# A change to a kernel

A Trainium2 kernel in raw Bass. Each change is traced through the code before it is run; then its result is given, and at the end why.

## The inputs

From the reference program:

~~~python
D_MODEL = 1024
BATCH = 1
SEQ = 256
DEPTH = 2
N_MIXERS = 2
DN_HEADS = 8
DN_HEAD_DIM = 128
DN_DIM = DN_HEADS * DN_HEAD_DIM
DN_CONV = 4
DN_CHUNK = 64
DN_IN = 4 * DN_DIM + 2 * DN_HEADS
MB_HEADS = 8
MB_HEAD_DIM = D_MODEL // MB_HEADS
MB_DIM = MB_HEADS * MB_HEAD_DIM
MB_BLOCK = 256
MB_TOPK = 3
MB_QCHUNK = 16
D_FF = 4 * D_MODEL
RMS_EPS = 1e-6
N_DN_LAYERS = (DEPTH + 1) // 2
N_MB_LAYERS = DEPTH // 2
DEPTH_2 = 1
CHUNK = 64
Q_BLOCK = 128
MEM_LEN = 256
HEAD_DIM = 64
BR_W = 512
N_BRANCH = 4
A_HEADS = BR_W // (2 * HEAD_DIM)
F_HEADS = BR_W // HEAD_DIM
CONV_W = BR_W
CONV_K = 31
SC_W = BR_W
SC_K = 3
IN_COLS = 3 * BR_W + (3 * BR_W + F_HEADS) + 2 * CONV_W + 3 * SC_W
X_HEADS = 4
X_HEAD_DIM = 128
X_W = X_HEADS * X_HEAD_DIM
D_FF_2 = 2816
FFN_K = 3
EPS = 1e-6
_drawn_inputs = setup_inputs
def setup_inputs(seed=0):
    out = dict(first_inputs(seed))
    for name, value in second_inputs(seed + 1).items():
        if name != "x":
            out[name + "_2"] = value
    return out
def setup_inputs(seed=0):
    import zlib
    import numpy as np
    out = dict(_drawn_inputs(seed))
    spreads = {}
    factors = {'dn_out_norm_g': 3.51,
     'b_fgt_2': 33.992,
     'lam_q1_2': 7.963,
     'lam_k1_2': 5.698,
     'lam_k2_2': 5.034,
     'diff_norm_2': 2.888,
     'b_glu_2': 8.0,
     'conv_dw_b_2': 4.078,
     'conv_ln_g_2': 2.929,
     'conv_ln_b_2': 8.0,
     'b_gate_2': 8.0,
     'ffn_dw_b_2': 3.634,
     'mlp_norm_g': 2.805}
    for name, (base, spread) in spreads.items():
        noise = np.random.default_rng([zlib.crc32(name.encode()), seed]).standard_normal(out[name].shape)
        drawn = base * np.exp(spread * noise) if base else spread * noise
        out[name] = __import__('jax').numpy.asarray(drawn.astype(out[name].dtype))
    for name, factor in factors.items():
        out[name] = (out[name] * factor).astype(out[name].dtype)
    return out
~~~

## The kernel

This version passes the check below. Parts that the changes do not touch are left out, as marked.

~~~python
from contextlib import ExitStack
import concourse.bass as bass
from concourse import mybir
F32 = mybir.dt.float32
F32R = mybir.dt.float32r
I32 = mybir.dt.int32
ALU = mybir.AluOpType
ACT = mybir.ActivationFunctionType
AX = mybir.AxisListType.X
P = 128
T = 256
NT = T // P
D = 1024
KT = D // P
# ... lines 15 to 19 left out
EPS = 1e-6
class Mark:
    def __init__(self, sem, value, step=0):
        self.sem, self.value, self.step = sem, value, step
# ... lines 24 to 26 left out
class Signal:
    def __init__(self, sem):
        self.sem, self.count = sem, 0
    def next(self):
        self.count += 1
        return Mark(self.sem, self.count)
    def many(self, n):
        return [self.next() for _ in range(n)]
    def loop(self, iterations, n):
        out = [Mark(self.sem, self.count + k + 1, n) for k in range(n)]
        self.count += n * iterations
        return out
class Use:
    def __init__(self, bank, n, step=0):
        self.bank, self.n, self.step, self.ps = bank, n, step, bank.ps
        self.filled, self.freed = bank.filled, bank.freed
# ... lines 43 to 47 left out
        self.ps, self.filled, self.freed, self.count = ps, filled, freed, 0
    def use(self):
        self.count += 1
        return Use(self, self.count - 1)
# ... lines 52 to 57 left out
        self.sem, self.n = sem, 0
# ... lines 59 to 61 left out
class Part:
    def __init__(self, pe=None, act=None, dve=None, pool=None, acc=None, ready=None, parts=None,
                 uba=None, uss=None, squares=None, on_d=None, y=None, pe_cum=None, dve_cum=None,
                 uc=None, last=None, pe_turn=None, act_copy=None):
        self.pe, self.act, self.dve, self.pool = pe, act, dve, pool
        self.acc, self.ready, self.parts = acc, ready, parts
        self.uba, self.uss, self.squares, self.on_d, self.y = uba, uss, squares, on_d, y
        self.pe_cum, self.dve_cum, self.uc, self.last = pe_cum, dve_cum, uc, last
        self.pe_turn, self.act_copy = pe_turn, act_copy
class Block:
    def __init__(self, U, use=None, dst=None, tokens=False, scale=1.0, uses=None):
        self.U, self.use, self.dst, self.tokens, self.scale, self.uses = U, use, dst, tokens, scale, uses
# ... lines 74 to 86 left out
        self.exp, self.turned, self.squares, self.y_hi = exp, turned, squares, y_hi
        self.max, self.normalise, self.scaled, self.y_lo = max, normalise, scaled, y_lo
        self.root = root
def build(nc, A, out):
    ctx = ExitStack()
    with ctx:
        def sb(name, shape, dt=F32, c=ctx):
            return c.enter_context(nc.sbuf_tensor(name, shape, dt))
        def sem(name):
            return ctx.enter_context(nc.semaphore(name))
# ... lines 97 to 99 left out
        xhi = sb("xhi", [P, KT, T], F32R)
        xlo = sb("xlo", [P, KT, T], F32R)
# ... lines 102 to 108 left out
        ones = sb("ones", [P, P])
        nones = sb("nones", [P, P])
        upper = sb("upper", [P, P])
# ... lines 112 to 116 left out
        sm = sb("sm", [P, 256])
# ... lines 118 to 126 left out
        for b in range(8):
            ps = ctx.enter_context(nc.psum_tensor(f"bank{b}", [P, 512], F32))
            banks.append(Bank(ps, sem(f"filled{b}"), sem(f"freed{b}")))
        G, O = banks[:4], banks[4:]
# ... lines 131 to 141 left out
        norm_kinds = [[Signal(sem(f"{kind}_{what}")) for what in ("sums", "means", "roots")]
# ... lines 143 to 182 left out
        def load(sp, U, src, n=0, i=0):
# ... lines 184 to 190 left out
        def split_hi(act, U, n=0, i=0):
            V = U + AHEAD
            if not n and V >= total_units:
                return
            s = V % RING
            r = V % RAW
            act.wait_ge(raw_in[r], 16 * (V // RAW + 1) + (16 * (n // RAW) * i if n else 0))
            if V >= RING:
                act.wait_ge(unit_begun, at_unit(V - RING + 2, n, i))
            nc.scalar.activation(whi[:, s, :], raw[:, r, :], ACT.Copy).then_inc(hi_ready, 1)
        def split_lo(dve, U, n=0, i=0):
            V = U + AHEAD
            if not n and V >= total_units:
                return
            s = V % RING
            dve.wait_ge(hi_ready, at_unit(V + 1, n, i))
            nc.vector.tensor_tensor(wlo[:, s, :], raw[:, V % RAW, :], f32(whi[:, s, :]),
                                    ALU.subtract).then_inc(lo_ready, 1)
# ... lines 209 to 222 left out
        def narrow_copy(act, use, n):
            act.wait_ge(use.filled, use.n + 1)
            nc.scalar.activation(head_rows[0:n, 0:T], use.ps[0:n, 0:T], ACT.Copy).then_inc(use.freed, 1)
# ... lines 226 to 234 left out
        def gemm_features(pe, U, use, ahi, alo, n=0, i=0, kts=KT, wk0=0, begins=True, norm=None):
            s = U % RING
            pe.wait_ge(lo_ready, at_unit(U + 1, n, i))
            if use.n:
                pe.wait_ge(use.freed, use.at(i))
            wh, wl = wview(whi, s, KT), wview(wlo, s, KT)
            order = [(f, k) for f in range(2) for k in range(kts)]
            if norm:
                order = [(f, k) for half in range(2) for f in range(2) for k in range(4 * half, 4 * half + 4)]
            for f, k in order:
                if norm and f == 0 and k % 4 == 0:
                    for use_ in (norm.parts[k // 4], norm.parts[2 + k // 4]):
                        pe.wait_ge(use_.freed, use_.n + 1)
                fs = slice(f * P, (f + 1) * P)
                ins = mm3(pe, use.ps[:, f * T:(f + 1) * T], wh[:, wk0 + k, fs], wl[:, wk0 + k, fs],
                          ahi[:, k, :], alo[:, k, :], f == 0 and k == 0,
                          f == 1 and k == kts - 1, begins and f == 0 and k == 0)
            ins.then_inc(use.filled, 1)
        def features_part(pe, U, use, ahi, alo, first, last):
            s = U % RING
            if first == 0:
                pe.wait_ge(lo_ready, U + 1)
                if use.n:
                    pe.wait_ge(use.freed, use.n)
            wh, wl = wview(whi, s, KT), wview(wlo, s, KT)
            for n in range(first, last):
                f, k = n // KT, n % KT
                fs = slice(f * P, (f + 1) * P)
                ins = mm3(pe, use.ps[:, f * T:(f + 1) * T], wh[:, k, fs], wl[:, k, fs], ahi[:, k, :], alo[:, k, :],
                          n == 0, n == 2 * KT - 1, n == 0)
            if last == 2 * KT:
                ins.then_inc(use.filled, 1)
# ... lines 267 to 279 left out
        def gemm_rows(pe, U, uses, ahi, alo, first=False, last=False, n=0, i=0):
# ... lines 281 to 285 left out
            for k, t in order:
                ts = slice(t * P, (t + 1) * P)
                for c in range(2):
                    cs = slice(c * 512, (c + 1) * 512)
# ... lines 290 to 297 left out
        def gemm_rows_by_tile(pe, Us, uses, operands, ready, first=False, between=None):
            for t in range(NT):
                ts = slice(t * P, (t + 1) * P)
                for n, U in enumerate(Us):
# ... lines 302 to 308 left out
                    for k in range(2):
                        for c in range(2):
                            cs = slice(c * 512, (c + 1) * 512)
# ... lines 312 to 324 left out
        mhalf = sb("mhalf", [P, 32])
# ... lines 326 to 414 left out
        def transposed_norm(src, g_ap, src_ready, dst_hi, dst_lo):
# ... lines 416 to 450 left out
            def act_part(act, q):
                act.wait_ge(uses[q].filled, uses[q].n + 1)
                nc.scalar.activation(part(dst_hi, q), ps4(q), ACT.Copy).then_inc(hi[q].sem, 1)
# ... lines 454 to 469 left out
        def add_rows(uses):
            def dve_tile(dve, t):
                for c in range(2):
                    use = uses[2 * t + c]
                    dve.wait_ge(use.filled, use.n + 1)
                    hs = h[:, t, c * 512:(c + 1) * 512]
                    nc.vector.tensor_tensor(hs, use.ps[:, :], hs, ALU.add).then_inc(use.freed, 1)
# ... lines 477 to 550 left out
        def dve_hand_over(dve, add, norm, last, kv=None):
# ... lines 552 to 671 left out
        HN = 8
        qkv = extra[:, 96:96 + 6144].rearrange("p (f t) -> p f t", f=24)
        zt = common[:, 0:2048].rearrange("p (f t) -> p f t", f=8)
        sq = common[:, 2048:6144].rearrange("p (f t) -> p f t", f=16)
# ... lines 676 to 695 left out
        beta, gg, gcum, egc = (sm[:, 32 + 16 * j:48 + 16 * j].rearrange("p (t n) -> p t n", t=2) for j in range(4))
        rsq = sm[:, 96:128]
        rq, rk = (rsq[:, 16 * j:16 * j + 16].rearrange("p (t n) -> p t n", t=2) for j in range(2))
        tmp = [sm[:, 128 + 16 * j:144 + 16 * j].rearrange("p (t n) -> p t n", t=2) for j in range(5)]
        nbk, nbek, kdec = (sm[:, 208 + 16 * j:224 + 16 * j].rearrange("p (t n) -> p t n", t=2) for j in range(3))
        sso, fo = (smo[:, 16 * j:16 * j + 16].rearrange("p (t n) -> p t n", t=2) for j in range(2))
        msn = smo[:, 32:64]
        def deltanet_in(norm):
            W = A["dn_w_in"][0]
# ... lines 705 to 721 stand in the diff
                        narrow_product(pe, una)
                    elif u == 2:
                        narrow_turn(pe, una, uba, 16)
# ... lines 725 to 746 stand in the diff
                                                     ACT.Silu).then_inc(silus[u].sem, 1)
            def act_square(act, u):
                act.wait_ge(silus[u].sem, silus[u].value)
                s2 = slice(2 * u, 2 * u + 2)
                nc.scalar.activation(sq[:, s2, :], qkv[:, s2, :], ACT.Square).then_inc(squares[u].sem, 1)
            def act_in(act):
                for u in range(12):
                    split_hi(act, units[u])
# ... lines 755 to 776 left out
                    if u >= 8:
# ... lines 778 to 780 left out
                        for hd in range(4):
                            n = 4 * (c // 2) + hd
# ... lines 783 to 789 stand in the diff
            def dve_scalars(dve, u):
                if u == 3:
                    dve.wait_ge(uba.filled, uba.n + 1)
                    nc.vector.tensor_copy(sm[:, 0:32], uba.ps[:, 0:32]).then_inc(uba.freed, 1)
                    dve.wait_ge(uba.freed, uba.n + 1)
                    link(dve, nc.vector.tensor_tensor(tmp[1], ba[:, :, 8:16], bc3(dtb, 2), ALU.add))
                    link(dve, nc.vector.tensor_scalar(tmp[2], tmp[1], -1.0, None, ALU.mult))
                    link(dve, nc.vector.tensor_tensor(tmp[2], tmp[2], tmp[1], ALU.max))
                    nc.vector.tensor_scalar(tmp[1], tmp[1], 0.0, None, ALU.max).then_inc(z_d.sem, 1)
                elif u == 5:
# ... lines 800 to 806 left out
                    link(dve, nc.vector.tensor_tensor(tmp[2], tmp[2], tmp[0], ALU.subtract))
                    link(dve, nc.vector.tensor_tensor(tmp[1], tmp[1], tmp[2], ALU.add))
                elif u == 7:
                    dve.wait_ge(l1.sem, l1.value)
                    link(dve, nc.vector.tensor_tensor(tmp[1], tmp[1], tmp[4], ALU.add))
                    dve.wait_ge(al.sem, al.value)
                    link(dve, nc.vector.tensor_tensor(tmp[1], tmp[1], bc3(alog, 2), ALU.mult))
# ... lines 814 to 827 stand in the diff
                    dve.wait_ge(first_tap[u].sem, first_tap[u].value)
                    for j in (2, 1, 0):
                        for f in range(2):
# ... lines 831 to 838 left out
                                ins.then_inc(uses[u].freed, 1)
                            else:
# ... lines 841 to 849 stand in the diff
            act.wait_ge(b.use.filled, b.use.n + 1)
# ... lines 851 to 878 stand in the diff
            z_silu = Signal(sem("dn_z_silu")).next()
            o_ss, o_ms, o_rt = (Signal(sem(n_)).many(2) for n_ in ("dn_o_squares", "dn_o_means", "dn_o_roots"))
            on_d = [Signal(sem(f"dn_on{g}")).many(2) for g in range(2)]
            y_hi, y_lo = ([Signal(sem(f"dn_y_{w}{g}")).many(2) for g in range(2)] for w in ("hi", "lo"))
            q_d = Signal(sem("dn_qs")).many(2)
# ... lines 884 to 896 left out
            def four(pe, use, lhs, rhs):
                free(pe, use)
                for hd in range(4):
                    ins = pe.matmul(blk(use, hd), lhs(hd), rhs(hd), start=(hd == 0), stop=(hd == 3),
                                    skip_group_check=True)
# ... lines 902 to 907 left out
            def pe_z(pe, j, a, b):
                features_part(pe, z[j].U, z[j].use, xhi, xlo, a, b)
            def pe_decays(pe, c):
# ... lines 911 to 919 stand in the diff
                free(pe, uRB[c])
                pe.matmul(uRB[c].ps[:, :], ones[:, :], flat(dgb[c]), start=True, stop=True).then_inc(uRB[c].filled, 1)
            def pe_turn_first(pe, c):
                pe.wait_ge(b_done[c].sem, b_done[c].value)
                turn_four(pe, uT[c], lambda hd: xt[c][:, hd, :])
# ... lines 925 to 950 stand in the diff
                    for c in range(4):
                        use = lv[s - 1][c][2] if s else uT[c]
# ... lines 953 to 961 left out
            def pe_output(pe):
# ... lines 963 to 991 left out
                for g in range(2):
                    pe_z(pe, 3, 10 * g, 10 + 6 * g)
                    for pr in range(2):
                        pe.wait_ge(on_d[g][pr].sem, on_d[g][pr].value)
# ... lines 996 to 1000 left out
                        ins.then_inc(uY[g][pr].filled, 1)
# ... lines 1002 to 1005 left out
            def act_exp(act, c):
                act.wait_ge(uD[c].filled, uD[c].n + 1)
                if c >= 2:
                    act.wait_ge(uG[c - 2].freed, uG[c - 2].n + 1)
                nc.scalar.activation(flat(dk[c % 2]), uD[c].ps[:, :], ACT.Exp).then_inc(uD[c].freed, 1)
            def act_keys(act, c):
                g, t = CH[c]
                act.wait_ge(nbk_d.sem, nbk_d.value)
                for hd in range(4):
                    n = 4 * g + hd
                    ins = nc.scalar.activation(dgb[c][:, hd, :], ident[:, :], ACT.Copy, scale=nbk[:, t, n:n + 1])
                ins.then_inc(keys_spread[c].sem, 1)
            def act_ident(act, c):
                act.wait_ge(uG[c].freed, uG[c].n + 1)
                nc.scalar.activation(xt[c], bc3(ident[:, :], 4), ACT.Copy).then_inc(ident_in[c].sem, 1)
            def act_turned(act, c, use):
                act.wait_ge(use.filled, use.n + 1)
# ... lines 1023 to 1030 stand in the diff
                act_exp(act, 2)
# ... lines 1032 to 1046 stand in the diff
                    for c in range(4):
                        use = lv[s][c][0]
                        act.wait_ge(use.filled, use.n + 1)
                        nc.scalar.activation(flat(yb[c]), use.ps[:, :], ACT.Copy).then_inc(use.freed, 1)
                    if s < 2:
                        split_hi(act, z[s].U)
                    elif s == 2:
# ... lines 1054 to 1059 stand in the diff
            def act_copy(act, dst, use):
                act.wait_ge(use.filled, use.n + 1)
                nc.scalar.activation(flat(dst), use.ps[:, :], ACT.Copy).then_inc(use.freed, 1)
            def act_output_squares(act, g, t):
                for hd in range(4):
                    n = 4 * g + hd
                    ins = nc.scalar.activation(trash[g][t][:, hd, :], on[g][t][:, hd, :], ACT.Square,
                                               scale=rq[:, t, n:n + 1], accum_out=sso[:, t, n:n + 1])
# ... lines 1068 to 1073 stand in the diff
                        n = 4 * g + hd
                        ins = nc.scalar.activation(kd[g][:, hd, :], blk(uK[g], hd), ACT.Copy,
                                                   scale=kdec[:, 0, n:n + 1])
                    ins.then_inc(uK[g].freed, 1)
                for g in range(2):
                    act_copy(act, uu[g][0], uU0[g])
                for g in range(2):
                    act_copy(act, st[g], uS[g])
                    act_copy(act, on[g][0], uO0[g])
                act.wait_ge(uO0[0].freed, uO0[0].n + 1)
                act_output_squares(act, 0, 0)
                for g in range(2):
# ... lines 1086 to 1102 stand in the diff
                act_levels(act)
                act_output(act)
            parts = [[(hhi[:, pr], hlo[:, pr]) for pr in range(2)],
                     [(xhi[:, 2 * pr:2 * pr + 2, :], xlo[:, 2 * pr:2 * pr + 2, :]) for pr in range(2)]]
            def ytmp(g, pr):
                return yt[g][:, 512 * pr:512 * pr + 512].rearrange("p (f t) -> p f t", f=2)
            def link(dve, ins):
# ... lines 1110 to 1117 stand in the diff
                dve.wait_ge(egc_a.sem, egc_a.value)
                nc.vector.tensor_tensor(nbek, nbk, egc, ALU.mult).then_inc(dve_self.sem, dve_self.add(1))
            def dve_matrices(dve, c):
                g, t = CH[c]
                dve.wait_ge(uD[c].freed, uD[c].n + 1)
                for hd in range(4):
                    n = 4 * g + hd
                    nc.vector.scalar_tensor_tensor(dk[c % 2][:, hd, :], dk[c % 2][:, hd, :], rk[:, t, n:n + 1], upper[:, :],
# ... lines 1126 to 1133 left out
            def dve_first(dve, c):
                dve.wait_ge(uG[c].freed, uG[c].n + 1)
                dve.wait_ge(uRB[c].filled, uRB[c].n + 1)
                nc.vector.tensor_tensor(flat(bm[c]), uRB[c].ps[:, :], flat(bm[c]), ALU.mult)\
                    .then_inc(uRB[c].freed, 1)
                dve.wait_ge(uRB[c].freed, uRB[c].n + 1)
                dve.wait_ge(ident_in[c].sem, ident_in[c].value)
                nc.vector.copy_predicated(xt[c], bc3(levels[:, 0, :].bitcast(I32), 4), bm[c]).then_inc(b_done[c].sem, 1)
            def dve_setup(dve):
                dve_scales(dve)
# ... lines 1144 to 1157 stand in the diff
                        use = lv[s][c][1]
                        dve.wait_ge(use.filled, use.n + 1)
                        nc.vector.copy_predicated(xt[c], bc3(levels[:, s + 1, :].bitcast(I32), 4),
                                                  use.ps[:, :].rearrange("p (h n) -> p h n", h=4)).then_inc(use.freed, 1)
                    if s < 2:
                        split_lo(dve, z[s].U)
# ... lines 1164 to 1169 left out
            def dve_output(dve):
# ... lines 1171 to 1173 left out
                for g in range(2):
# ... lines 1175 to 1181 left out
                    dve.wait_ge(uQS[g].filled, uQS[g].n + 1)
                    for hd in range(4):
# ... lines 1184 to 1190 stand in the diff
                    nc.vector.tensor_tensor(flat(on[g][1]), uO1[g].ps[:, :], flat(qs[g]), ALU.add)\
                        .then_inc(uO1[g].freed, 1)
                for g in range(2):
                    hs = slice(4 * g, 4 * g + 4)
# ... lines 1195 to 1200 stand in the diff
                        for e in range(2):
                            for t in range(NT):
                                hd = 2 * pr + e
# ... lines 1204 to 1220 stand in the diff
                split_lo(dve, z[3].U)
            def dve_f(dve):
# ... lines 1223 to 1225 left out
            def pool_first(pool):
                pool.wait_ge(una.freed, una.n + 1)
                for c in range(2):
                    nc.gpsimd.tensor_copy(xt[c], bc3(ident[:, :], 4)).then_inc(ident_in[c].sem, 1)
            def pool_f(pool):
                for g in range(2):
                    hs = slice(4 * g, 4 * g + 4)
                    pool.wait_ge(o_ms[g].sem, o_ms[g].value)
                    nc.gpsimd.tensor_tensor(fo[:, :, hs], fo[:, :, hs], mhalf[:, 0:8].rearrange("p (t n) -> p t n", t=2),
                                            ALU.pow).then_inc(o_rt[g].sem, 1)
            return Part(pe=pe_f, act=act_f, dve=dve_f, pool=pool_f, on_d=on_d[0], y=y_lo, parts=parts[0] + parts[1],
                        pe_turn=pool_first)
# ... lines 1238 to 1274 left out
        def block_copy(act, b):
            act.wait_ge(b.use.filled, b.use.n + 1)
            nc.scalar.activation(b.dst, b.use.ps[:, :], ACT.Copy, scale=b.scale).then_inc(b.use.freed, 1)
# ... lines 1278 to 1286 left out
        def attend(e, q_use, k_use, v_use, q, k, v, n_lane, kind, slopes=None, ydst=None,
# ... lines 1288 to 1339 left out
            def act_exp(act):
                for g_, group in enumerate(lane_groups):
                    act.wait_ge(m_neg[g_].sem, m_neg[g_].value)
                    for x in group:
                        for t, (a_, b_) in enumerate(segs):
                            src = us[x].ps[:, a_:b_] if full else buf[x][:, a_:b_]
                            c = 2 * x + t
                            ins = nc.scalar.activation(buf[x][:, a_:b_], src, ACT.Exp, bias=mcol[:, c:c + 1],
                                                       scale=scale, accum_out=scol[:, c:c + 1])
                            if full and t == 1:
                                ins.then_inc(us[x].freed, 1)
                    if not full:
                        ins.then_inc(e_done[g_].sem, 1)
# ... lines 1353 to 1382 left out
            def pe_turn(pe):
                for x in t_lanes:
                    pe.wait_ge(p_done[x // per].sem, p_done[x // per].value)
                    if ut[x].n:
                        pe.wait_ge(ut[x].freed, ut[x].n)
                    for _, _, a_, b_ in blocks:
                        ins = pe.transpose(ut[x].ps[:, b_:b_ + P], buf[x][:, a_:a_ + P], ident[:, :])
                    ins.then_inc(ut[x].filled, 1)
            def act_turn(act):
                for x in t_lanes:
                    act.wait_ge(ut[x].filled, ut[x].n + 1)
                    nc.scalar.activation(buf[x], ut[x].ps[:, 0:W_], ACT.Copy).then_inc(ut[x].freed, 1)
            def pe_values(pe):
                if v_use:
                    pe.wait_ge(v_use.freed, v_use.n + 1)
                for n, x in enumerate(t_lanes):
                    pe.wait_ge(ut[x].freed, ut[x].n + 1)
                    if kind == "diff":
# ... lines 1401 to 1403 left out
                        pe.matmul(u.ps[:, 0:P], buf[x][:, 0:P], v(n, 0), start=True, stop=True,
                                  skip_group_check=True)
                        pe.matmul(u.ps[:, P:2 * P], buf[x][:, P:2 * P], v(n, 0), start=True, stop=False,
                                  skip_group_check=True)
                        pe.matmul(u.ps[:, P:2 * P], buf[x][:, 2 * P:3 * P], v(n, 1), start=False,
                                         stop=True, skip_group_check=True).then_inc(u.filled, 1)
                        continue
                    if kind == "half":
                        u, pr = uv[x // 2], slice(64 * (x % 2), 64 * (x % 2) + 64)
# ... lines 1413 to 1427 left out
                    pe.matmul(o[:, 0:256], v(x, 0), buf[x][:, 0:256], start=True, stop=False,
                              skip_group_check=True)
                    if full:
                        ins = pe.matmul(o[:, 0:256], v(x, 1), buf[x][:, 256:512], start=False, stop=True,
                                        skip_group_check=True)
                    else:
                        ins = pe.matmul(o[:, P:2 * P], v(x, 1), buf[x][:, 256:384], start=False, stop=True,
                                        skip_group_check=True)
# ... lines 1436 to 1438 left out
            if kind != "diff":
                def act_y(act):
                    for n, u in enumerate(uv):
                        act.wait_ge(u.filled, u.n + 1)
                        nc.scalar.activation(ydst(0, n), u.ps[:, 0:w], ACT.Copy).then_inc(y_hi[n].sem, 1)
# ... lines 1444 to 1463 left out
            def pool_rt(pool):
# ... lines 1465 to 1468 left out
                nc.gpsimd.tensor_tensor(ra, msa, mhalf[:, 0:4], ALU.pow).then_inc(o_rt.sem, 1)
# ... lines 1470 to 1487 left out
            def act_y2(act):
                act.wait_ge(uy.filled, uy.n + 1)
                nc.scalar.activation(ydst(0, 0), uy.ps[:, :], ACT.Copy, scale=diff_g8).then_inc(y_hi[0].sem, 1)
                nc.scalar.activation(mx[:, 44:45], ra[:, 0:1], ACT.Copy).then_inc(y_hi[1].sem, 1)
            def dve_y2(dve):
                dve.wait_ge(y_hi[1].sem, y_hi[1].value)
                nc.vector.scalar_tensor_tensor(ydst(1, 0), uy.ps[:, :], diff_g8, f32(ydst(0, 0)),
                                                       ALU.mult, ALU.subtract).then_inc(uy.freed, 1)
# ... lines 1496 to 1578 left out
        def forget_gates(norm):
            un, ug, uc = O[0].use(), O[0].use(), O[1].use()
# ... lines 1581 to 1589 left out
            def pe_turn(pe):
                narrow_turn(pe, un, ug, 8)
            def act_copy(act):
                narrow_copy(act, un, 8)
            def pe_cum(pe):
                pe.wait_ge(f_d.sem, f_d.value)
                if uc.n:
                    pe.wait_ge(uc.freed, uc.n)
                pe.matmul(uc.ps[:, 0:8], upper[:, :], lf[:, 0:8], start=True, stop=True, skip_group_check=True)
                pe.matmul(uc.ps[:, 8:16], ones[:, :], lf[:, 0:8], start=True, stop=False, skip_group_check=True)
                pe.matmul(uc.ps[:, 8:16], upper[:, :], lf[:, 8:16], start=False, stop=True,
                                  skip_group_check=True).then_inc(uc.filled, 1)
# ... lines 1602 to 1608 left out
            def dve_f(dve):
                def link(ins):
                    ins.then_inc(dve_self.sem, dve_self.add(1))
                    dve.wait_ge(dve_self.sem, dve_self.n)
                pair = lam_in.rearrange("p (a b n) -> p a b n", a=2, b=2)
# ... lines 1614 to 1635 left out
                nc.vector.tensor_tensor(lf, lt[0], lt[3], ALU.subtract).then_inc(f_d.sem, 1)
            def dve_cum(dve):
                dve.wait_ge(uc.filled, uc.n + 1)
                nc.vector.tensor_copy(c_col, uc.ps[:, 0:16]).then_inc(uc.freed, 1)
            return Part(pe=pe_f, act=act_f, dve=dve_f, pe_cum=pe_cum, dve_cum=dve_cum, uc=uc, pe_turn=pe_turn,
                        act_copy=act_copy)
        def block2(norm, gates0):
# ... lines 1643 to 1665 left out
            ys_d, ys_h, ys_lo = (Signal(sem(n_)).next() for n_ in ("short_f32", "short_hi", "short_lo"))
# ... lines 1667 to 1697 left out
            def dve_short_lo(dve):
                dve.wait_ge(ys_h.sem, ys_h.value)
                nc.vector.tensor_tensor(blo[:, 12:16, :].rearrange("p f t -> p (f t)"), sbb,
                                        f32(bhi[:, 12:16, :].rearrange("p f t -> p (f t)")),
                                        ALU.subtract).then_inc(ys_lo.sem, 1)
# ... lines 1703 to 1733 left out
            u_ready = Signal(sem("conv_u_ready")).many(2)
# ... lines 1735 to 1748 left out
            diag_done = Signal(sem("diag_done")).many(2)
            def dve_diag(dve, m):
                dve.wait_ge(gates0.uc.freed, gates0.uc.n + 1)
# ... lines 1752 to 1815 left out
            r_p = Signal(sem("conv_root")).next()
            r_d, n_d, s_a, y_lo = (Signal(sem(n_)).next()
                                   for n_ in ("conv_root_diag", "conv_normed", "conv_hi", "conv_lo"))
            sqv = conv_u.rearrange("p f t -> p (f t)")[:, 0:1024].rearrange("p (f t) -> p f t", f=4)
            roots = sqv[:, 0, :]
# ... lines 1821 to 2539 left out
~~~

## The check

Each version is built for the chip and then run in the instruction-level simulator with its race detector on. The run must end, and the outputs must be finite and agree with the reference within bounds. A version can fail by a data race, a semaphore race, a deadlock, NaN or inf, wrong values, a read of memory that it has not written, or a refusal by the build. The simulator fills memory that was never written with NaN and refuses most reads of bytes that still belong to an earlier tile.

## Change 1, to the kernel above

~~~diff
--- before.py
+++ after.py
@@ -705,17 +705,32 @@
             units = [unit(features(W, 256 * u)) for u in range(12)]
             uses = [G[u % 4].use() for u in range(12)]
             una, uba = O[0].use(), O[0].use()
-            uss, ugc, ugl = O[1].use(), O[2].use(), O[3].use()
+            ugc = O[2].use()
+            uss = {x: O[3].use() for x in (1, 0)}
             first_tap, silus = a2d.many(12), Signal(sem("dn_silu")).many(12)
             squares = Signal(sem("dn_square")).many(8)
             al, e1, e2, l1 = Signal(sem("dn_scalar_act")).many(4)
             z_d, u_d, g_d = Signal(sem("dn_scalar_dve")).many(3)
-            roots = Signal(sem("dn_root")).next()
+            roots = Signal(sem("dn_root")).many(2)
             gates_spread = Signal(sem("dn_gates_spread")).many(4)
+            def pe_square_sum(pe, x, n):
+                if n == 0 and uss[x].n:
+                    pe.wait_ge(uss[x].freed, uss[x].n)
+                t, hd = n // HN, n % HN
+                return pe.matmul(uss[x].ps[:, n:n + 1], sq[:, 8 * x + hd, t * P:(t + 1) * P], ones[:, 0:1],
+                                 start=(n == 0), stop=(n == 15), skip_group_check=True)
             def pe_in(pe):
                 wait_parts(pe, norm)
                 for u in range(12):
-                    gemm_features(pe, units[u], uses[u], xhi, xlo)
+                    if u == 10:
+                        for n in range(16):
+                            features_part(pe, units[u], uses[u], xhi, xlo, n, n + 1)
+                            if n == 0:
+                                pe.wait_ge(squares[7].sem, squares[7].value)
+                            ins = pe_square_sum(pe, 1, n)
+                        ins.then_inc(uss[1].filled, 1)
+                    else:
+                        gemm_features(pe, units[u], uses[u], xhi, xlo)
                     if u == 0:
                         constants.pe(pe)
                         pe.wait_ge(sm_lo.sem, sm_lo.value)
@@ -725,22 +740,14 @@
                     elif u == 8:
                         pe.wait_ge(tables_built, 1)
                         pe.wait_ge(g_d.sem, g_d.value)
-                        pe.matmul(ugc.ps[:, 0:16], upper[:, :], sm[:, 48:64], start=True, stop=True)\
-                            .then_inc(ugc.filled, 1)
-                        if ugl.n:
-                            pe.wait_ge(ugl.freed, ugl.n)
-                        pe.matmul(ugl.ps[:, 0:8], ones[:, :], sm[:, 48:56], start=True, stop=True)\
-                            .then_inc(ugl.filled, 1)
-                    elif u == 9:
-                        pe.wait_ge(squares[7].sem, squares[7].value)
-                        for x in range(2):
-                            for t in range(NT):
-                                for hd in range(HN):
-                                    c = 16 * x + 8 * t + hd
-                                    ins = pe.matmul(uss.ps[:, c:c + 1], sq[:, 8 * x + hd, t * P:(t + 1) * P],
-                                                    ones[:, 0:1], start=(c == 0), stop=(c == 31),
-                                                    skip_group_check=True)
-                        ins.then_inc(uss.filled, 1)
+                        pe.matmul(ugc.ps[:, 0:16], upper[:, :], sm[:, 48:64], start=True, stop=True,
+                                  skip_group_check=True)
+                        pe.matmul(ugc.ps[:, 16:24], ones[:, :], sm[:, 48:56], start=False, stop=True,
+                                  skip_group_check=True).then_inc(ugc.filled, 1)
+            def pe_query_sums(pe):
+                for n in range(16):
+                    ins = pe_square_sum(pe, 0, n)
+                ins.then_inc(uss[0].filled, 1)
             def finish_unit(act, u):
                 act.wait_ge(uses[u].freed, uses[u].n + 1)
                 nc.scalar.activation(qkv[:, 2 * u:2 * u + 2, :], qkv[:, 2 * u:2 * u + 2, :],
@@ -783,7 +790,6 @@
                             ins = nc.scalar.activation(dgu[c][:, hd, :], upper[:, :], ACT.Copy,
                                                        scale=gg[:, c % 2, n:n + 1])
                         ins.then_inc(gates_spread[c].sem, 1)
-                finish_unit(act, 11)
             def link(dve, ins):
                 ins.then_inc(dve_self.sem, dve_self.add(1))
                 dve.wait_ge(dve_self.sem, dve_self.n)
@@ -814,14 +820,15 @@
                     nc.vector.tensor_scalar(gg, tmp[1], -1.0, None, ALU.mult).then_inc(g_d.sem, 1)
                 elif u == 9:
                     dve.wait_ge(ugc.filled, ugc.n + 1)
-                    nc.vector.tensor_copy(gcum, ugc.ps[:, 0:16].rearrange("p (t n) -> p t n", t=2)).then_inc(ugc.freed, 1)
-                    dve.wait_ge(ugc.freed, ugc.n + 1)
-                    dve.wait_ge(ugl.filled, ugl.n + 1)
-                    nc.vector.tensor_tensor(kdec[:, 0, :], ugl.ps[:, 0:8], gcum[:, 0, :], ALU.subtract)\
-                        .then_inc(ugl.freed, 1)
+                    link(dve, nc.vector.tensor_copy(gcum, ugc.ps[:, 0:16].rearrange("p (t n) -> p t n", t=2)))
+                    nc.vector.tensor_tensor(kdec[:, 0, :], ugc.ps[:, 16:24], gcum[:, 0, :], ALU.subtract)\
+                        .then_inc(ugc.freed, 1)
                 elif u == 10:
-                    dve.wait_ge(uss.filled, uss.n + 1)
-                    nc.vector.tensor_scalar(msn, uss.ps[:, 0:32], EPS, None, ALU.add).then_inc(uss.freed, 1)
+                    dve_square_means(dve, 1)
+            def dve_square_means(dve, x):
+                dve.wait_ge(uss[x].filled, uss[x].n + 1)
+                nc.vector.tensor_scalar(msn[:, 16 * x:16 * x + 16], uss[x].ps[:, 0:16], EPS, None, ALU.add)\
+                    .then_inc(uss[x].freed, 1)
             def dve_in(dve):
                 for u in range(12):
                     split_lo(dve, units[u])
@@ -841,9 +848,13 @@
                                 ins.then_inc(dve_self.sem, dve_self.add(1))
                     dve_scalars(dve, u)
             def pool_in(pool):
-                pool.wait_ge(uss.freed, uss.n + 1)
-                nc.gpsimd.tensor_tensor(rsq, msn, mhalf[:, :], ALU.pow).then_inc(roots.sem, 1)
-            return Part(pe=pe_in, act=act_in, dve=dve_in, pool=pool_in, uc=(una, ugc, ugl, roots, gates_spread))
+                for x in (1, 0):
+                    cs = slice(16 * x, 16 * x + 16)
+                    pool.wait_ge(uss[x].freed, uss[x].n + 1)
+                    nc.gpsimd.tensor_tensor(rsq[:, cs], msn[:, cs], mhalf[:, 0:16], ALU.pow).then_inc(roots[x].sem, 1)
+            return Part(pe=pe_in, act=act_in, dve=dve_in, pool=pool_in, uc=(una, ugc, roots, gates_spread),
+                        pe_turn=pe_query_sums, act_copy=lambda act: finish_unit(act, 11),
+                        dve_cum=lambda dve: dve_square_means(dve, 0))
         def z_block(j, bank):
             return block_of(A["dn_w_in"][0], 3 * D + 256 * j, bank)
         def act_z(act, b, j, func):
@@ -851,28 +862,29 @@
             nc.scalar.activation(zt[:, 2 * j:2 * j + 2, :], two(b.use.ps[:, :]), func).then_inc(b.use.freed, 1)
         def deltanet_chains(proj):
             B = G + O
-            una, ugc, ugl, roots, gates_spread = proj.uc
+            una, ugc, roots, gates_spread = proj.uc
             CH = [(c // 2, c % 2) for c in range(4)]
             z = [z_block(0, B[6]), z_block(1, B[7])]
             uD, uRB, uG, uKQ = [], [], [], []
             for c in range(4):
-                a, b, k = B[3 * (c % 2):3 * (c % 2) + 3]
+                a, b, k = (B[0], B[1], B[2]) if c % 2 == 0 else (B[4], B[5], B[3])
                 uD.append(a.use())
-                uRB.append(a.use())
                 uG.append(b.use())
                 uKQ.append(k.use())
-            uT = [B[2 * c].use() for c in range(4)]
+                uRB.append(k.use())
+            uT = [B[n].use() for n in (0, 4, 1, 5)]
             lv = [[(B[2 * c].use(), B[2 * c + 1].use(), B[2 * c].use() if s < 5 else None) for c in range(4)]
                   for s in range(6)]
             uK, uV = [B[0].use(), B[3].use()], [[B[3 * g + 1 + t].use() for t in range(2)] for g in range(2)]
             uU0, uS, uO0 = ([B[3 * g + j].use() for g in range(2)] for j in range(3))
             uKS, uQS, uU1 = ([B[3 * g + j].use() for g in range(2)] for j in range(3))
             uO1 = [B[3 * g].use() for g in range(2)]
-            uY = [[B[3 * g + 1 + pr].use() for pr in range(2)] for g in range(2)]
+            uY = [[B[n].use() for n in pair] for pair in ((1, 2), (0, 3))]
             z += [z_block(2, B[6]), z_block(3, B[7])]
             nbk_d = Signal(sem("dn_nbk")).next()
             egc_a, kl_a = Signal(sem("dn_decay")).many(2)
             kdec_d = Signal(sem("dn_decay_dve")).next()
+            rq_d = Signal(sem("dn_query_roots")).next()
             keys_spread = Signal(sem("dn_keys_spread")).many(4)
             ident_in = Signal(sem("dn_ident_in")).many(4)
             b_done = Signal(sem("dn_b_done")).many(4)
@@ -911,9 +923,11 @@
                 pe.wait_ge(gates_spread[c].sem, gates_spread[c].value)
                 free(pe, uD[c])
                 pe.matmul(uD[c].ps[:, :], lowerk, flat(dgu[c]), start=True, stop=True).then_inc(uD[c].filled, 1)
-            def pe_grams(pe, c):
+            def pe_gram(pe, c):
                 g, t = CH[c]
                 four(pe, uG[c], lambda hd: kt_(g, hd, t), lambda hd: kt_(g, hd, t))
+            def pe_cross(pe, c):
+                g, t = CH[c]
                 four(pe, uKQ[c], lambda hd: kt_(g, hd, t), lambda hd: qt_(g, hd, t))
             def pe_keys(pe, c):
                 pe.wait_ge(keys_spread[c].sem, keys_spread[c].value)
@@ -925,26 +939,32 @@
             def pe_setup(pe):
                 pe_decays(pe, 0)
                 pe_decays(pe, 1)
-                pe_grams(pe, 0)
-                pe_grams(pe, 1)
+                pe_gram(pe, 0)
+                pe_cross(pe, 0)
+                pe_gram(pe, 1)
+                proj.pe_turn(pe)
+                pe_cross(pe, 1)
+                pe_decays(pe, 2)
                 pe_z(pe, 0, 0, 4)
                 pe_keys(pe, 0)
-                pe_z(pe, 0, 4, 8)
+                pe_decays(pe, 3)
+                pe_z(pe, 0, 4, 7)
                 pe_keys(pe, 1)
-                pe_z(pe, 0, 8, 12)
-                pe_decays(pe, 2)
-                pe_grams(pe, 2)
-                pe_z(pe, 0, 12, 16)
-                pe_decays(pe, 3)
-                pe_grams(pe, 3)
-                pe_z(pe, 1, 0, 5)
+                pe_gram(pe, 2)
+                pe_z(pe, 0, 7, 11)
+                pe_turn_first(pe, 0)
+                pe_gram(pe, 3)
+                pe_cross(pe, 2)
+                pe_z(pe, 0, 11, 16)
+                pe_turn_first(pe, 1)
+                pe_cross(pe, 3)
+                pe_z(pe, 1, 0, 3)
                 pe_keys(pe, 2)
-                pe_z(pe, 1, 5, 9)
+                pe_z(pe, 1, 3, 8)
                 pe_keys(pe, 3)
-                pe_turn_first(pe, 0)
-                pe_turn_first(pe, 1)
-                pe_z(pe, 1, 9, 16)
+                pe_z(pe, 1, 8, 12)
                 pe_turn_first(pe, 2)
+                pe_z(pe, 1, 12, 16)
                 pe_turn_first(pe, 3)
             def pe_levels(pe):
                 for s in range(6):
@@ -1023,8 +1043,8 @@
                 nc.scalar.activation(flat(xi[c]), use.ps[:, :], ACT.Copy).then_inc(use.freed, 1)
             def act_setup(act):
                 act_exp(act, 0)
+                act_exp(act, 1)
                 act_keys(act, 0)
-                act_exp(act, 1)
                 act_keys(act, 1)
                 act.wait_ge(ugc.freed, ugc.n + 1)
                 nc.scalar.activation(egc, gcum, ACT.Exp).then_inc(egc_a.sem, 1)
@@ -1032,15 +1052,14 @@
                 act_keys(act, 2)
                 act_exp(act, 3)
                 act_keys(act, 3)
-                act.wait_ge(ugl.freed, ugl.n + 1)
                 nc.scalar.activation(kdec[:, 0, :], kdec[:, 0, :], ACT.Exp).then_inc(kl_a.sem, 1)
+                act_turned(act, 0, uT[0])
+                act_ident(act, 2)
                 act_z(act, z[0], 0, ACT.Copy)
-                act_turned(act, 0, uT[0])
                 act_turned(act, 1, uT[1])
-                act_ident(act, 2)
-                act_z(act, z[1], 1, ACT.Copy)
                 act_ident(act, 3)
                 act_turned(act, 2, uT[2])
+                act_z(act, z[1], 1, ACT.Copy)
                 act_turned(act, 3, uT[3])
             def act_levels(act):
                 for s in range(6):
@@ -1054,6 +1073,7 @@
                         for b in z[0:2]:
                             act.wait_ge(b.use.freed, b.use.n + 1)
                         nc.scalar.activation(zt[:, 0:4, :], zt[:, 0:4, :], ACT.Silu).then_inc(z_silu.sem, 1)
+                        proj.act_copy(act)
                     if s < 5:
                         for c in range(4):
                             act_turned(act, c, lv[s][c][2])
@@ -1068,6 +1088,7 @@
                 return ins
             def act_output(act):
                 act.wait_ge(kdec_d.sem, kdec_d.value)
+                act.wait_ge(rq_d.sem, rq_d.value)
                 for g in range(2):
                     act.wait_ge(uK[g].filled, uK[g].n + 1)
                     for hd in range(4):
@@ -1086,17 +1107,17 @@
                     act_copy(act, uu[g][1], uU1[g])
                 act.wait_ge(uO0[1].freed, uO0[1].n + 1)
                 act_output_squares(act, 1, 0)
-                split_hi(act, z[2].U)
                 for g in range(2):
                     act.wait_ge(uO1[g].freed, uO1[g].n + 1)
                     act_output_squares(act, g, 1).then_inc(o_ss[g].sem, 1)
+                split_hi(act, z[2].U)
                 act_z(act, z[2], 2, ACT.Silu)
                 for g in range(2):
-                    if g:
-                        act_z(act, z[3], 3, ACT.Silu)
                     for pr in range(2):
                         act.wait_ge(uY[g][pr].freed, uY[g][pr].n + 1)
                         nc.scalar.activation(parts[g][pr][0], ytmp(g, pr), ACT.Copy).then_inc(y_hi[g][pr].sem, 1)
+                    if g == 0:
+                        act_z(act, z[3], 3, ACT.Silu)
                 split_hi(act, z[3].U)
             def act_f(act):
                 act_setup(act)
@@ -1110,8 +1131,7 @@
                 ins.then_inc(dve_self.sem, dve_self.add(1))
                 dve.wait_ge(dve_self.sem, dve_self.n)
             def dve_scales(dve):
-                dve.wait_ge(roots.sem, roots.value)
-                link(dve, nc.vector.tensor_scalar(rsq[:, 0:16], rsq[:, 0:16], 128.0 ** -0.5, None, ALU.mult))
+                dve.wait_ge(roots[1].sem, roots[1].value)
                 nc.vector.scalar_tensor_tensor(nbk, beta, -1.0, rk, ALU.mult, ALU.mult).then_inc(nbk_d.sem, 1)
             def dve_decays(dve):
                 dve.wait_ge(nbk_d.sem, nbk_d.value)
@@ -1144,14 +1164,18 @@
                 dve_matrices(dve, 0)
                 dve_matrices(dve, 1)
                 dve_first(dve, 0)
+                proj.dve_cum(dve)
                 dve_first(dve, 1)
-                dve_decays(dve)
                 dve_matrices(dve, 2)
                 dve_matrices(dve, 3)
                 dve_first(dve, 2)
                 dve_first(dve, 3)
+                dve_decays(dve)
                 dve.wait_ge(kl_a.sem, kl_a.value)
                 nc.vector.tensor_tensor(kdec[:, 0, :], kdec[:, 0, :], rk[:, 0, :], ALU.mult).then_inc(kdec_d.sem, 1)
+                dve.wait_ge(roots[0].sem, roots[0].value)
+                nc.vector.tensor_scalar(rsq[:, 0:16], rsq[:, 0:16], 128.0 ** -0.5, None, ALU.mult)\
+                    .then_inc(rq_d.sem, 1)
             def dve_levels(dve):
                 for s in range(6):
                     for c in range(4):
@@ -1184,7 +1208,6 @@
                         n = 4 * g + hd
                         ins = nc.vector.tensor_scalar(qs[g][:, hd, :], blk(uQS[g], hd), egc[:, 1, n:n + 1], None, ALU.mult)
                     ins.then_inc(uQS[g].freed, 1)
-                split_lo(dve, z[2].U)
                 for g in range(2):
                     dve.wait_ge(uQS[g].freed, uQS[g].n + 1)
                     dve.wait_ge(uO1[g].filled, uO1[g].n + 1)
@@ -1195,6 +1218,9 @@
                     dve.wait_ge(o_ss[g].sem, o_ss[g].value)
                     nc.vector.tensor_scalar(fo[:, :, hs], sso[:, :, hs], 1.0 / 128, EPS, ALU.mult, ALU.add)\
                         .then_inc(o_ms[g].sem, 1)
+                split_lo(dve, z[2].U)
+                for g in range(2):
+                    hs = slice(4 * g, 4 * g + 4)
                     dve.wait_ge(o_rt[g].sem, o_rt[g].value)
                     link(dve, nc.vector.tensor_tensor(fo[:, :, hs], fo[:, :, hs], rq[:, :, hs], ALU.mult))
                     for pr in range(2):
@@ -1204,17 +1230,21 @@
                                 ins = nc.vector.tensor_scalar(on[g][t][:, hd, :], on[g][t][:, hd, :],
                                                               fo[:, t, 4 * g + hd:4 * g + hd + 1], None, ALU.mult)
                         ins.then_inc(on_d[g][pr].sem, 1)
-                for g in range(2):
-                    if g == 0:
-                        dve.wait_ge(z_silu.sem, z_silu.value)
-                    else:
-                        for b in z[2:4]:
-                            dve.wait_ge(b.use.freed, b.use.n + 1)
-                    for pr in range(2):
+                pairs_ = [(g, pr) for g in range(2) for pr in range(2)]
+                for n in range(5):
+                    if n < 4:
+                        g, pr = pairs_[n]
+                        if n == 0:
+                            dve.wait_ge(z_silu.sem, z_silu.value)
+                        elif n == 2:
+                            for b in z[2:4]:
+                                dve.wait_ge(b.use.freed, b.use.n + 1)
                         dve.wait_ge(uY[g][pr].filled, uY[g][pr].n + 1)
                         h2 = slice(4 * g + 2 * pr, 4 * g + 2 * pr + 2)
                         nc.vector.scalar_tensor_tensor(ytmp(g, pr), two(uY[g][pr].ps[:, :]), dn_gn, zt[:, h2, :],
                                                        ALU.mult, ALU.mult).then_inc(uY[g][pr].freed, 1)
+                    if n:
+                        g, pr = pairs_[n - 1]
                         dve.wait_ge(y_hi[g][pr].sem, y_hi[g][pr].value)
                         nc.vector.tensor_tensor(parts[g][pr][1], ytmp(g, pr), f32(parts[g][pr][0]), ALU.subtract)\
                             .then_inc(y_lo[g][pr].sem, 1)
~~~

### Trace

1. The hunks, in order.
   - 705: `ugl` goes. `ugc` stays in O[2]. `uss` becomes two uses of O[3], x=1 declared first. `roots` becomes `Signal(...).many(2)`. `pe_square_sum` is new, and unit 10 interleaves `features_part` with 16 column matmuls.
   - 725: `ugc` gets a second matmul into columns 16:24. The 32-column sum block goes and `pe_query_sums` is new.
   - 783: `finish_unit(act, 11)` leaves `act_in`.
   - 814: `kdec` reads `ugc` columns 16:24. `dve_square_means(dve, x)` writes half of `msn`.
   - 841: `pool_in` becomes a loop over x in (1, 0). The Part gains `pe_turn`, `act_copy` and `dve_cum`.
   - 851: banks of uD, uG, uKQ, uRB, uT and uY are reassigned. `rq_d` is new.
   - 911 and 925: grams are split and the PE setup is reordered.
   - 1023 to 1086: the ACT order changes, unit 11's SiLU moves to level s=2, and ACT waits on `rq_d`.
   - 1110 to 1204: `dve_scales` waits on `roots[1]`; `proj.dve_cum`, `dve_decays` and the rq scaling move; the y loop is pipelined.

2. Unit 10. `features_part` for n = 0, 1, ..., 15 goes to G[2], and `pe_square_sum` column n goes to O[3]. Can the two open groups clear each other's written-bits? The Trainium skill's PSUM page limits a first matmul's clear to its own 2 KiB bank. G[2] and O[3] are different banks. The lo_ready and freed waits occur at `first == 0`, and `begins` is passed as `n == 0`. The filled increment comes at last = 16. This interleaving closes.

3. `uss[1]` columns: n=0 is t=0, hd=0, start. n=8 is t=1, hd=0. n=15 is stop. `sq[:, 8 * x + hd, ...]` with x=1 covers rows 8 to 15, which are the keys. The wait on `squares[7]` is met before column 0, and squares 0 to 7 share one counting semaphore filled by ACT. The x=0 columns come later on PE, after the same wait. Values agree with the old 32-column layout.

4. `ugc`: the start=True matmul on columns 0:16 clears the bank's bits, and the second, start=False, lands on columns 16:24 with clear bits and overwrites. The filled increment sits on the last matmul. DVE copies `gcum` under `link`, then writes `kdec[:, 0, :]` and increments `ugc.freed`. ACT's wait on `ugc.freed` before `egc` also covers the later `kdec` exp, so removal of the `ugl` wait closes.

5. Bank order in the chains. B[2] serves KQ0, RB0, KQ2, RB2; B[3] serves KQ1, RB1, KQ3, RB3; B[0] serves D0, D2, T0; B[4] serves D1, D3, T1; B[1] serves G0, G2, T2; B[5] serves G1, G3, T3. PE issues D0, D1, G0, KQ0, G1, query sums, KQ1, D2, RB0, D3, RB1, G2, T0, G3, KQ2, T1, KQ3, RB2, RB3, T2, T3. Per bank, the issue order matches the declaration order.

6. Root handshake: which value does each half get? `many(2)` returns `[self.next() for _ in range(n)]`, and `next` adds one to the count and returns `Mark(self.sem, self.count)`. Both marks therefore share semaphore `dn_root`: `roots[0].value` = 1 and `roots[1].value` = 2.

7. Pool side by hand. Trip one has x=1: wait `uss[1].freed`, pow on columns 16:32, `.then_inc(roots[x].sem, 1)`. The semaphore becomes 1. Trip two has x=0: wait `uss[0].freed >= uss[0].n + 1`, pow on columns 0:16, increment to 2. So the first completion, the key roots, gives 1, while its mark asks for 2.

8. DVE side. `dve_setup` begins with `dve_scales(dve)`, whose first line is `dve.wait_ge(roots[1].sem, roots[1].value)`, a wait for 2. That needs both Pool trips. What frees `uss[0]`? `.then_inc(uss[x].freed, 1)` in `dve_square_means(dve, 0)`, reached through `dve_cum`. The printed call is `proj.dve_cum(dve)` in `dve_setup`, after `dve_scales`, `dve_matrices` 0 and 1 and `dve_first(dve, 0)`. In `dve_in`, the u == 10 branch calls only `dve_square_means(dve, 1)`.

9. Could anything else advance O[3]'s freed count? `uss[0]` is the second use there and the next printed use is `z[1]` on B[7] = O[3]. Its PE start, `pe_z(pe, 1, 0, 3)`, waits for freed to reach `z[1].use.n`, which requires `uss[0]` to be freed. No help comes from there. PE also meets `pe_keys(pe, 0)` earlier, which waits for `keys_spread[0]`; ACT's `act_keys` waits for `nbk_d`, which DVE sets only after the stuck wait.

10. The cycle is DVE waiting for `dn_root` >= 2, Pool trip two waiting for `uss[0].freed`, and that increment standing later in the DVE queue. The Trainium skill's PSUM page gives the VectorE queue as strict FIFO, so the later instruction cannot pass the wait. PE does fill `uss[0]`: `proj.pe_turn(pe)` follows `pe_gram(pe, 1)`, none of which needs the roots. The filled bank does not help, since only DVE frees it.

11. Remaining places. Unit 11's SiLU at s=2 precedes the level's `act_turned` calls, and its `uses[11].freed` wait is already met by the convolution. `dve_decays` after `dve_first(dve, 3)` needs `egc_a`, set before `act_exp(act, 2)`. The late wait on `roots[0].value` = 1 would pass on the key half alone, but it stands behind the stuck wait, the one for 2, so it adds no earlier fault. In the y loop, trip n=1 issues pair 1's product before pair 0's low part. The hidden `yt` and `sq` overlays are left out and do not bear on the stop.

12. Weighing: the swapped root values meet the wait at the first instruction of `dve_setup`, on every schedule and whatever the data. No earlier fault appears in the printed input-projection code. The forecast is that DVE and Pool wait on each other for ever, with ACT and PE stopping behind them.

Verdict before the run: it deadlocks (chance of passing: 3 in 100).

### Result

The version deadlocked.

~~~text
DeadlockException: Deadlock detected!
simulate(): machine quiescent with 22 timeline(s) still parked — deadlock:
  core 0 I-107: parked on SemWait { wait: SyncWait { sync_type: semaphore, id: 119, ant_name: Some("lo_ready"), wait_mode: sem_ge_imm, wait_value: Some(16), wait_reg: None }, receive_overhead_ns: 0 }
  core 0 I-12192: parked on SemWait { wait: SyncWait { sync_type: semaphore, id: 115, ant_name: Some("freed7"), wait_mode: sem_ge_imm, wait_value: Some(3), wait_reg: None }, receive_overhead_ns: 35 }
  core 0 I-2431: parked on SemWait { wait: SyncWait { sync_type: semaphore, id: 174, ant_name: Some("dn_root"), wait_mode: sem_ge_imm, wait_value: Some(2), wait_reg: None }, receive_overhead_ns: 7 }
  core 0 I-5185: parked on SemWait { wait: SyncWait { sync_type: semaphore, id: 180, ant_name: Some("dn_keys_spread"), wait_mode: sem_ge_imm, wait_value: Some(1), wait_reg: None }, receive_overhead_ns: 12 }
[cut]
~~~

## Trying a fix

Steps 6 to 10 found this: the parked wait for `dn_root` at 2 is `roots[1]` in `dve_scales`, though the key half completes first. A repair can number marks in Pool order (1, 0); reversing them where declared serves both waits and keeps the early key start.

~~~diff
--- before.py
+++ after.py
@@ -712,5 +712,5 @@
             al, e1, e2, l1 = Signal(sem("dn_scalar_act")).many(4)
             z_d, u_d, g_d = Signal(sem("dn_scalar_dve")).many(3)
-            roots = Signal(sem("dn_root")).many(2)
+            roots = dict(zip((1, 0), Signal(sem("dn_root")).many(2)))
             gates_spread = Signal(sem("dn_gates_spread")).many(4)
             def pe_square_sum(pe, x, n):
~~~

`roots[1]` now waits for 1, which Pool gives before it needs `uss[0]`, and `roots[0]` waits for 2, so the query scaling follows both powers. Pool's second increment is ordered after its first, so the wait for 1 is no semaphore race. The remaining risk is a second fault that the stop hid, such as left-out code that lays other data over `sq` while the query sums still read it. The printed bank order speaks for a pass. Chance of passing: 90 in 100.

The patched version passed the check.

The pass confirms that renumbering the marks ends the stop and that no further fault shows in the simulator; the patched version was not run on a chip. It also answers the forecast's doubt about data laid over `sq`, for the simulator alone. The patch cures the fault: it adds no wait and gives up no overlap or part of the change.

## Why change 1 failed

The deciding rule comes from the code: a mark is a count on one shared semaphore, so its value has to follow the order of the increments. Before the change `roots` was a single mark, raised by one Pool instruction, and the `uss` release that it needed stood in `dve_in`, ahead of `dve_scales`. The cycle is in the program's own waits, and the Trainium skill's hang page lists unsatisfiable semaphore waits as a cause, so a chip would hang too (not run).

The trace in hindsight. The trace's forecast was right. Steps 6 to 8 decided it, and step 10 closed the cycle. One detail of step 9 is false, that `uss[0]` is the second use of O[3]: the parked wait on `freed7` is for 3, which as Pool's `uss[0].n + 1` makes `uss[0]` the bank's third use. It is second only within `uss`, and the argument does not change. The message gives the value that the parked wait asks for; it does not print the semaphore's own value. Step 11 saw that `roots[0].value` = 1 passes on the key half alone; in the patched version that value is 2. Step 11's claim that `uses[11].freed` is met rests partly on left-out convolution lines, and step 11 leaves the `yt` and `sq` overlays open. The deadlock tests neither, but the patched version keeps both arrangements, so its pass settles them for the simulator.

To carry over. When one completion is split into several marks of one counting semaphore, compare the order in which the marks are numbered with the order in which the increments are issued. Then check that whatever the later increment needs does not stand behind a wait for it.
